# A change to a kernel

A Trainium2 kernel in Tile. Each change is traced through the code before it is run; then its result is given, and at the end why.

## The inputs

From the reference program:

~~~python
D_MODEL = 2048
BATCH = 1
SEQ = 256
DEPTH = 2
N_MIXERS = 2
N_MLSTM = (DEPTH + 1) // 2
N_GDN = DEPTH // 2
CHUNK = 64
EPS = 1e-6
ML_H = 4
ML_DV = D_MODEL // ML_H
ML_DQK = ML_DV // 2
GATE_SOFTCAP = 15.0
GK_H = 16
GV_H = 32
GD_K = 128
GD_V = 128
CONV_K = 4
MEM_LEN = 256
XA_H = 4
XA_DH = 128
D_FF = 4 * D_MODEL
ML_SPLITS = np.cumsum([ML_H * ML_DQK, ML_H * ML_DQK, ML_H * ML_DV, ML_H * ML_DV, ML_H]).tolist()
ML_IN = 2 * ML_H * ML_DQK + 2 * ML_H * ML_DV + 2 * ML_H
GDN_QKV = 2 * GK_H * GD_K + GV_H * GD_V
GDN_SPLITS = np.cumsum([GDN_QKV, GV_H * GD_V, GV_H]).tolist()
GDN_IN = GDN_QKV + GV_H * GD_V + 2 * GV_H
kernel_name = "hybrid_mlstm_gdn_memxattn_sandwich"
_drawn_inputs = setup_inputs
def setup_inputs(seed: int = 0) -> dict:
    key = jax.random.key(seed)
    ks = jax.random.split(key, 24)
    f32 = jnp.float32
    def nrm(k, shape, fan_in):
        return jax.random.normal(k, shape, f32) * (fan_in ** -0.5)
    def gain(k, shape):
        return 1.0 + 0.02 * jax.random.normal(k, shape, f32)
    dt = jnp.exp(jax.random.uniform(ks[20], (N_GDN, GV_H), f32) * (math.log(0.1) - math.log(0.001)) + math.log(0.001))
    return {
        "x": jax.random.normal(ks[0], (BATCH, SEQ, D_MODEL), f32),
        "mem": jax.random.normal(ks[1], (BATCH, MEM_LEN, D_MODEL), f32),
        "norm_g": gain(ks[2], (DEPTH, 6, D_MODEL)),
        "mem_norm_g": gain(ks[3], (D_MODEL,)),
        "w_mem_kv": nrm(ks[4], (D_MODEL, 2 * XA_H * XA_DH), D_MODEL),
        "w_xq": nrm(ks[5], (DEPTH, D_MODEL, XA_H * XA_DH), D_MODEL),
        "w_xo": nrm(ks[6], (DEPTH, XA_H * XA_DH, D_MODEL), XA_H * XA_DH),
        "w_up": nrm(ks[7], (DEPTH, D_MODEL, D_FF), D_MODEL),
        "w_down": nrm(ks[8], (DEPTH, D_FF, D_MODEL), D_FF),
        "mlstm_w_in": nrm(ks[9], (N_MLSTM, D_MODEL, ML_IN), D_MODEL),
        "mlstm_b_gates": jnp.concatenate([0.1 * jax.random.normal(ks[10], (N_MLSTM, ML_H), f32),
                                          3.0 + 3.0 * jax.random.uniform(ks[11], (N_MLSTM, ML_H), f32)], axis=-1),
        "mlstm_head_g": gain(ks[12], (N_MLSTM, ML_H * ML_DV)),
        "mlstm_w_out": nrm(ks[13], (N_MLSTM, ML_H * ML_DV, D_MODEL), ML_H * ML_DV),
        "gdn_w_in": nrm(ks[14], (N_GDN, D_MODEL, GDN_IN), D_MODEL),
        "gdn_conv_w": nrm(ks[15], (N_GDN, CONV_K, GDN_QKV), CONV_K),
        "gdn_a_log": jnp.log(jax.random.uniform(ks[16], (N_GDN, GV_H), f32, 1.0, 16.0)),
        "gdn_dt_bias": dt + jnp.log(-jnp.expm1(-dt)),
        "gdn_norm_g": gain(ks[17], (N_GDN, GD_V)),
        "gdn_w_out": nrm(ks[18], (N_GDN, GV_H * GD_V, D_MODEL), GV_H * GD_V),
    }
def setup_inputs(seed=0):
    import zlib
    import numpy as np
    out = dict(_drawn_inputs(seed))
    spreads = {}
    factors = {}
    for name, (base, spread) in spreads.items():
        noise = np.random.default_rng([zlib.crc32(name.encode()), seed]).standard_normal(out[name].shape)
        drawn = base * np.exp(spread * noise) if base else spread * noise
        out[name] = __import__('jax').numpy.asarray(drawn.astype(out[name].dtype))
    for name, factor in factors.items():
        out[name] = (out[name] * factor).astype(out[name].dtype)
    return out
~~~

## The kernel

This version passes the check below. Parts that the changes do not touch are left out, as marked.

~~~python
from contextlib import ExitStack
import concourse.bass as bass
from concourse import mybir
from concourse.masks import make_identity
from concourse._compat import with_exitstack
F32 = mybir.dt.float32
F32R = mybir.dt.float32r
AF = mybir.ActivationFunctionType
ALU = mybir.AluOpType
AX = mybir.AxisListType
PSUM = bass.MemoryType.PSUM
P = 128
T = 256
D = 2048
KB = D // P
UK = 4
UN = 512
EPS = 1e-6
ML_H, ML_DQK, ML_DV = 4, 256, 512
CAP = 15.0
GV_H, GK_H = 32, 16
GDN_QKV, GDN_Z = 8192, 4096
XA_H, XA_DH = 4, 128
D_FF = 8192
NQ = 8
FQ = D_FF // NQ
FK = FQ // P
FULL = (1, 2, 3, 4, 5)
URGENT = 200
COL_MEM, COL_HEAD, COL_GDN, COL_CONV = 192, 208, 224, 256
SOLVE_FROM = 6
class Weights:
    def __init__(self, tc, ctx, ahead, bufs):
        self.nc, self.tc = tc.nc, tc
        self.raw = ctx.enter_context(tc.tile_pool(name="wraw", bufs=bufs[0]))
        self.hi = ctx.enter_context(tc.tile_pool(name="whi", bufs=bufs[1]))
        self.lo = ctx.enter_context(tc.tile_pool(name="wlo", bufs=bufs[2]))
        self.plan, self.ready, self.ahead, self.done, self.taken = [], [], ahead, 0, 0
        self.first, self.splits, self.n_pair = 0, None, 0
    def add(self, key, w, k0, kn, n0, nn, tall=False):
        kk, un = (kn, P) if tall else (UK * P, UN)
        for n in range(n0, n0 + nn, un):
            w_n = min(un, n0 + nn - n)
            for k in range(k0, k0 + kn, kk):
                self.plan.append((key, w[k : min(k + kk, k0 + kn), n : n + w_n], None))
    def add_pair(self, key, w, k0, n0, parts, whole):
        src = w[k0 : k0 + 2 * P, n0 : n0 + 2 * UN]
        self.plan += [(key, src, (part, whole)) for part in parts]
    def begin_pair(self, key, src, part, whole):
        nc, i = self.nc, self.done
        nf = 4 if part else 3
        if part == 0:
            self.n_pair += 1
            if whole:
                raw = self.rawp.tile([P, UK, UN], F32, tag=f"xs{self.n_pair % 2}", name=f"rawp{i}")
                rows_ = [raw[:, 0:2, :], raw[:, 2:4, :]]
            else:
                rows_ = [self.raw.tile([P, 2, UN], F32, tag="raw", name=f"raw{i}_{r}") for r in range(2)]
            for r in range(2):
                nc.sync.dma_start(rows_[r], src[r * P : (r + 1) * P, :].rearrange("p (b n) -> p b n", b=2))
            self.rows, self.sums = (rows_, raw if whole else None), []
        (rows_, raw), sums = self.rows, self.sums
        hi, lo = [], []
        def split():
            ht = self.hi.tile([P, UK, UN], F32R, tag="hi", name=f"hi{i}")
            lt = self.lo.tile([P, UK, UN], F32R, tag="lo", name=f"lo{i}")
# ... lines 67 to 76 left out
            t = self.tsum.tile([P, UK, UN], F32, tag="tsum", name=f"tsum{i}")
# ... lines 78 to 93 left out
    def begin(self, place=None):
        nc = self.nc
        if self.done == len(self.plan):
            return []
        key, src, part = self.plan[self.done]
        if part is not None:
            return self.begin_pair(key, src, *part)
        k, n = src.shape
        kb, i = k // P, self.done
        un = UN * UK // kb
        hi, lo, tiles, halves = [], [], [], []
        def take_tiles():
            if place:
                for j in range(kb):
                    for to, t in zip((hi, lo), place(j)):
                        to.append(t)
                return
            tiles.append(self.hi.tile([P, kb, un], F32R, tag="hi", name=f"hi{i}"))
            tiles.append(self.lo.tile([P, kb, un], F32R, tag="lo", name=f"lo{i}"))
            for to, t in zip((hi, lo), tiles):
                to += [t[:, j, :] for j in range(kb)]
        hb = kb // 2
        for k0 in range(0, kb, hb):
            raw = self.raw.tile([P, hb, un], F32, tag="raw", name=f"raw{i}_{k0}")
            nc.sync.dma_start(raw[:, :, :n], src[k0 * P : (k0 + hb) * P, :].rearrange("(kb p) n -> p kb n", p=P))
            def split(follow=None, k0=k0, raw=raw):
                if k0 == 0:
# ... lines 121 to 142 left out
    def prefetch(self, n):
        while self.done < min(len(self.plan), self.taken + n):
            for half in self.begin():
                with self.tc.high_priority(offset=self.first):
                    ins = half()
                if self.splits is not None and ins:
                    self.splits.append(ins[1])
    def take(self, key, ahead=None):
        self.prefetch(ahead or self.ahead)
        k, hi, lo, kb, n = self.ready[self.taken]
        assert k == key, (k, key)
        self.ready[self.taken] = None
        self.taken += 1
        return hi, lo, kb, n
@with_exitstack
def trunk(ctx: ExitStack, tc, x, mem, norm_g, mem_norm_g, w_mem_kv, w_xq, w_xo, w_up, w_down,
# ... lines 159 to 161 left out
    V, S, G, PE = nc.vector, nc.scalar, nc.gpsimd, nc.tensor
    const = ctx.enter_context(tc.tile_pool(name="const", bufs=1))
    ws = Weights(tc, ctx, ahead=3, bufs=(4, 3, 3))
    ws.rawp = const
    acts = ctx.enter_context(tc.tile_pool(name="acts", bufs=1))
    tmp = ctx.enter_context(tc.tile_pool(name="tmp", bufs=2))
    small = ctx.enter_context(tc.tile_pool(name="small", bufs=2))
    ps = ctx.enter_context(tc.tile_pool(name="ps", bufs=1, space=PSUM))
# ... lines 170 to 178 left out
    for l in range(2):
# ... lines 180 to 195 left out
        for c in range(NQ - 1):
            for f in range(FK):
                ws.add("up", w_up[l], 0, D, (c + 1) * FQ + f * P, P, tall=True)
                if c in FULL:
                    ws.add_pair("down2", w_down[l], c * FQ + f % 4 * 2 * P, f // 4 * 2 * UN, (0, 1), c > 0)
                else:
                    ws.add_pair("down2", w_down[l], c * FQ + f // 2 * 2 * P, 0, (f % 2,), c > 0)
            if c not in FULL:
                ws.add("down", w_down[l], c * FQ, FQ, 2 * UN, D - 2 * UN)
        ws.add("down", w_down[l], D_FF - FQ, FQ, 0, D)
    ident = const.tile([P, P], F32, name="ident")
    make_identity(nc, ident)
    ones = const.tile([P, P], F32, name="ones")
    G.memset(ones, 1.0)
    warm = const.tile([P, 1], F32, name="warm")
    eps_t = const.tile([P, 1], F32, name="eps_t")
    G.memset(eps_t, EPS)
    def mask(m, op, mult):
        G.memset(m, 1.0)
        G.affine_select(out=m, in_=m, compare_op=op, fill=0.0, base=0, pattern=[[mult, P]], channel_multiplier=-mult)
        return m
    masks, tri_gt = const.tile([P, 2, P], F32, name="masks"), const.tile([P, P], F32, name="tri_gt")
    tri_lt, tri_le = mask(masks[:, 0, :], ALU.is_gt, 1), mask(masks[:, 1, :], ALU.is_ge, 1)
    mask(tri_gt, ALU.is_gt, -1)
    def behind(ins, *others):
        for o in others:
            tc.add_manual_dep(ins.ins, o.ins.name, mybir.DependencyInfo(
                mybir.DependencyClass.NoSync, mybir.DependencyReason.DATA), reason="issue order")
    cols = const.tile([P, 512], F32, name="cols")
    rows = acts.tile([P, 4, P], F32, tag="h15", name="rows")
    mrows = small.tile([KB, P], F32, tag="mrows", bufs=1, name="mrows")
# ... lines 227 to 229 left out
    bg = const.tile([P, 8], F32, name="bg")
# ... lines 231 to 233 left out
    def gain(l, s, kb):
        c = (l * 6 + s) * 16 + kb
        return cols[:, c : c + 1]
    def psum(name):
        return ps.tile([P, 512], F32, tag="ps", bufs=3, name=name)
    def acc(name):
        return ps.tile([P, 512], F32, tag="acc", bufs=5, name=name)
    def t256(name, bufs=4):
        return tmp.tile([P, T], F32, tag="t256", bufs=bufs, name=name)
# ... lines 243 to 256 left out
    class Rms:
        def __init__(self, name, n=4):
            self.ss, self.name, self.n = small.tile([P, 2, n], F32, tag=f"ss{n}{name}", name="ss" + name), name, n
        def add(self, src, t, c):
            if self.n == 4:
                junk = tmp.tile([P, 512], F32, tag="pair", bufs=3, name="junk")
            else:
                junk = acts.tile([P, 1024], F32, tag="y0", name="junk")
            return S.activation(junk, src, AF.Square, accum_out=self.ss[:, t, c : c + 1])
        def sums(self):
            r = small.tile([P, 2], F32, tag="s" + self.name, name="s" + self.name)
            V.tensor_reduce(r, self.ss, AX.X, ALU.add)
            return r
        def rstd(self):
            r = self.sums()
            rsqrt(r, r, 1.0 / D, eps_t)
            return r
    def split_into(dst, src, scale=None):
        if scale is None:
            a = S.copy(dst[:, 0:T], src)
            return a, V.tensor_tensor(dst[:, T:], src, dst[:, 0:T], ALU.subtract)
        a = S.activation(dst[:, 0:T], src, AF.Copy, scale=scale)
        return a, V.scalar_tensor_tensor(dst[:, T:], src, scale, dst[:, 0:T], ALU.mult, ALU.subtract)
    def add_square(sums, src, first, eng):
        if first:
            S.activation(sums, src, AF.Square)
        else:
            sq = t256("sq")
            S.activation(sq, src, AF.Square)
            eng.tensor_tensor(sums, sums, sq, ALU.add)
    def token_sums(parts, name):
        p_ = psum(name)
        for i, s_ in enumerate(parts):
            for t in range(2):
                PE.matmul(p_[:, 2 * t : 2 * t + 2], s_[:, t * P : (t + 1) * P], ones[:, 0:2], start=(i == 0 and t == 0),
                          stop=(i == len(parts) - 1), skip_group_check=True)
        return p_[:, 0:4:2]
    def rsqrt(dst, src, scale, bias):
        S.activation(dst, src, AF.Sqrt, bias=bias, scale=scale)
        V.reciprocal(dst, dst)
    def spread(dst, col0, col1):
        for t, c in enumerate((col0, col1)):
            PE.matmul(dst[:, t * P : (t + 1) * P], c.to_broadcast([P, P]), ident, start=True, stop=True)
    class Bank:
        def __init__(self, t, wide):
            self.t, self.wide = t, wide
    def extra_unit(tag, t0):
        def place(j):
            if not isinstance(tag, str):
                return [tag.tile([P, 384], F32R, name=f"xw{i}{j}") for i in range(2)]
            return [acts.tile([P, UN], F32R, tag=f"{tag}{t0 + 4 * i + j}", name=f"xw{tag}{i}{j}") for i in range(2)]
        return ws.begin(place)
# ... lines 309 to 389 left out
    def prod_few(key, srcs):
        hi, _, nk, n = ws.take(key)
        a = acc(key)
        for k in range(nk):
            PE.matmul(a[: 2 * n], hi[k][:, : 2 * n], srcs[k][:, :], start=(k == 0), stop=(k == nk - 1))
        d = join(Bank(a, True), key, 2 * n)
        two = small.tile([2 * n, n], F32, tag="two" + key, bufs=1, name="two" + key)
        V.tensor_tensor(two, ident[: 2 * n, 0:n], ident[: 2 * n, n : 2 * n], ALU.add)
        p_ = psum(key + "p")
        for t in range(2):
            PE.matmul(p_[:, t * n : (t + 1) * n], d[: 2 * n, t * P : (t + 1) * P], two, start=True, stop=True)
        return p_[:, 0 : 2 * n].rearrange("p (t n) -> p t n", t=2)
    def prod_tok(key, srcs, n_ch, evac, after=None, post=None, start=None, free=None, split=False):
        nk = len(srcs)
        steps = [(c, k) for c in range(n_ch) for k in range(0, nk, UK)]
        accs, units, end = {}, {}, [None]
        def fetch(i):
            c, k = steps[i]
            if k == 0:
                if start:
                    start(c)
                for t in range(2):
                    accs[c, t] = acc(f"{key}{c}_{t}")
            units[i] = ws.take(key, 2 if i == 0 and nk == UK else None)
        def run(i, t, j0=0, j1=UK):
            c, k = steps[i]
            hi, lo, kb, n = units[i]
            a = accs[c, t]
            for j in range(j0, j1):
                kk = k + j
                sh, sl = srcs[kk][:, t * P : (t + 1) * P], srcs[kk][:, T + t * P : T + (t + 1) * P]
                PE.matmul(a, sh, hi[j], start=(kk == 0), stop=False)
                PE.matmul(a, sh, lo[j], start=False, stop=False)
                end[0] = PE.matmul(a, sl, hi[j], start=False, stop=(kk == nk - 1))
        def done(i, t):
            c, k = steps[i]
            if k + UK == nk:
                evac(c, t, accs[c, t])
# ... lines 428 to 479 left out
    def new_x():
        return [const.tile([P, D], F32, tag=f"xs{t}", name=f"xs{t}") for t in range(2)]
    xt, x_d = new_x(), tc.dram_tile([2, P, D], F32, name="x_d")
    class Chunk:
        def __init__(self, c):
            self.c = c
        def __getitem__(self, at):
            p, t, s_ = at
            lo = s_.start or 0
            hi = UN if s_.stop is None else s_.stop
            return xt[t][p, self.c * UN + lo : self.c * UN + hi]
    xk = [Chunk(c) for c in range(4)]
    def park(i):
        t, c = divmod(i, 2)
        x_ = xt[t][:, c * 1024 : (c + 1) * 1024]
        S.copy(x_[:1, 0:1], x_[:1, 0:1])
        nc.gpsimd.dma_start(x_d[t, :, c * 1024 : (c + 1) * 1024], x_)
    def unpark():
        xt[:] = new_x()
        for t in range(2):
            nc.gpsimd.dma_start(xt[t], x_d[t])
    def new_h(n=KB):
        return [acts.tile([P, 2 * T], F32R, tag=f"h{k}", name=f"h{k}") for k in range(n)]
    def new_u(n=KB):
        return [acts.tile([P, 2 * T], F32R, tag=f"u{k}", name=f"u{k}") for k in range(n)]
    def spread_sb(r, name):
        p_ = psum(name)
        spread(p_, r[:, 0:1], r[:, 1:2])
        b = acts.tile([P, T], F32, tag="rb", bufs=2, name="rb")
        S.copy(b, p_[:, 0:T])
        return b
    class Scales:
        def __init__(self, rstd, name):
            self.rstd, self.name, self.made = rstd, name, None
        def _make(self):
            if self.made is None:
                r = self.rstd()
                self.made = (r, spread_sb(r, self.name + "_rb"))
            return self.made
        tok = property(lambda self: self._make()[0])
        row = property(lambda self: self._make()[1])
    class Post:
        def __init__(self, l, s, nxt, bias=None, warm=False, early=False, gains=True):
            self.l, self.s, self.nxt, self.bias, self.g, self.r = l, s, nxt, bias, {}, {}
            self.warm, self.added, self.last_a, self.last_v, self.first = warm, None, None, None, None
            self.y = [acts.tile([P, 2, 512], F32, tag=f"y{c}", name=f"y{c}") for c in range(4)]
            self.rms, self.pre, self.h = Rms("post"), {}, [None] * KB
            self.early, self.more, self.y3 = early, None, {}
            for ch in range(4 if early else 2 if gains else 0):
                self.load_gain(ch)
        def load_gain(self, ch):
            if self.early:
                self.g[ch] = acts.tile([P, 512], F32, tag=f"u{12 + ch}", name=f"g{ch}")
            else:
                self.g[ch] = tmp.tile([P, 512], F32, tag="gain", name=f"g{ch}")
            src = norm_g[self.l : self.l + 1, self.s, ch * 512 : (ch + 1) * 512]
            (nc.gpsimd if self.early else nc.sync).dma_start(self.g[ch], src.to_broadcast([P, 512]))
        def add(self, ch, t, a, first):
            d = self.y[ch][:, t, :]
            return S.copy(d, a) if first else V.tensor_tensor(d, a, d, ALU.add)
        def take(self, ch, t, a, plus=False):
# ... lines 541 to 547 left out
            if ch == 2:
                p_ = self.pre[t] = small.tile([P, 1], F32, tag=f"pre{t}", name="pre")
# ... lines 550 to 552 left out
            if ch == 3:
                r = self.r[t] = small.tile([P, 1], F32, tag=f"rpost{t}", name="rpost")
# ... lines 555 to 558 left out
                if not self.nxt:
                    self.y3[t] = tmp.tile([P, 512], F32, tag="pair", bufs=3, name="y3")
# ... lines 561 to 572 left out
        def later(self, ins):
            if self.first:
                behind(ins, self.first)
        def residual(self, ch, t):
            x_, y_ = xk[ch][:, t, :], self.y3[t] if ch == 3 and self.y3 else self.y[ch][:, t, :]
            return V.scalar_tensor_tensor(x_, y_, self.r[t], x_, ALU.mult, ALU.add)
        def act(self, ins):
            if self.last_a and ins is not self.last_a:
                behind(ins, self.last_a)
            self.last_a = ins
        def vec(self, ins):
            if self.last_v and ins is not self.last_v:
                behind(ins, self.last_v)
            self.last_v = ins
        def half(self, ch, t):
            banks = [psum(f"lth{ch}") for _ in range(2)]
            for i in (0, 2, 1, 3):
                PE.transpose(banks[i // 2][:, i % 2 * P : (i % 2 + 1) * P], xk[ch][:, t, i * P : (i + 1) * P], ident)
            for i in (0, 2, 1, 3):
                kb = ch * 4 + i
                if t == 0:
                    self.h[kb] = acts.tile([P, 2 * T], F32R, tag=f"h{kb}", name=f"h{kb}")
                g_, d, s_ = gain(*self.nxt, kb), self.h[kb], banks[i // 2][:, i % 2 * P : (i % 2 + 1) * P]
                self.act(S.activation(d[:, t * P : (t + 1) * P], s_, AF.Copy, scale=g_))
                self.vec(V.scalar_tensor_tensor(d[:, T + t * P : T + (t + 1) * P], s_, g_, d[:, t * P : (t + 1) * P],
                                                ALU.mult, ALU.subtract))
        def both(self, ch):
            self.h[ch * 4 : ch * 4 + 4] = [acts.tile([P, 2 * T], F32R, tag=f"h{kb}", name=f"h{kb}")
                                           for kb in range(ch * 4, ch * 4 + 4)]
            for a, v in feed(xk[ch], ch, self.h, lambda k: gain(*self.nxt, k), every=True):
                self.act(a)
                self.vec(v)
        def square(self, half, t):
            self.act(self.x_rms.add(xt[t][:, half * 1024 : (half + 1) * 1024], t, half))
        def split(self, half):
            self.order(*half(self.order))
        def order(self, a, v):
            self.act(a)
            self.vec(v)
        def ahead(self):
            self.half(0, 0)
        def advance(self):
            if self.added:
                self.vec(self.added)
            self.half(1, 0)
            self.x_rms = Rms("x", 2)
            return self
# ... lines 620 to 653 left out
    kv = kv_stack.enter_context(tc.tile_pool(name="kv", bufs=1))
    kmT = kv.tile([P, XA_H, T], F32, name="kmT")
    vm = kv.tile([P, 2, 512], F32, name="vm")
    mtok = [acts.tile([P, 2, 512], F32, tag=f"y{c}", name=f"mtok{c}") for c in range(4)]
    mrms, xrms = Rms("mem"), Rms("x")
    def load(dst, src, c):
        return nc.sync.dma_start(dst[c], src[0, :, c * 512 : (c + 1) * 512].rearrange("(t p) d -> p t d", p=P))
    def squares(rms, tok, c, after):
        for t in range(2):
            behind(rms.add(tok[c][:, t, :], t, c), after)
    first = []
# ... lines 665 to 674 left out
    small_d(bg, mlstm_b_gates[0:1].to_broadcast([P, 8]))
    def warm_up(n, other=None):
        for _ in range(n):
            m = PE.matmul(idle[:, 0:P], ident, ones, start=True, stop=True)
            if other:
                behind(m, other)
        return m
# ... lines 682 to 686 left out
    def columns(i0, i1):
        cps = psum("cps")
        for i in range(i0, i1):
            PE.transpose(cps[:, i * P : (i + 1) * P], rows[:, i, :], ident)
        V.tensor_copy(cols[:, i0 * P : i1 * P], cps[:, i0 * P : i1 * P])
    mh, h0 = new_u(), new_h(15)
    last = []
    def chain(a, v):
        if last:
            behind(a, last[0])
            behind(v, last[1])
        last[:] = a, v
    def load_x(c):
        behind(V.memset(xk[c][:1, 0, 0:1], 0.0), splits[2 * c + 5])
        for t in range(2):
            nc.sync.dma_start(xk[c][:, t, :], x[0, t * P : (t + 1) * P, c * 512 : (c + 1) * 512])
    def mem_chunk(c, other=None):
        banks = [psum(f"mtp{c}") for _ in range(2)]
        for i in range(4):
            for t in range(2):
                m = PE.transpose(banks[i % 2][:, i // 2 * T + t * P : i // 2 * T + (t + 1) * P],
                                 mtok[c][:, t, i * P : (i + 1) * P], ident)
                if other:
                    behind(m, other)
        for i in range(4):
            k = c * 4 + i
            chain(*split_into(mh[k], banks[i % 2][:, i // 2 * T : (i // 2 + 1) * T], cols[:, COL_MEM + k : COL_MEM + k + 1]))
            if i % 2:
                chain(*first.pop(0)())
                splits.append(last[1])
        return m
    def next_chunk(u, other):
        if u == 3:
            return None
        if u:
            squares(mrms, mtok, u - 1, last[0])
        if u < 2:
            first.extend(ws.begin())
        return mem_chunk(u + 1, other)
    splits = []
    ws.splits = splits
# ... lines 728 to 733 left out
    h0 += [acts.tile([P, 2 * T], F32R, tag="h15", name="h15")]
    def x_chunk(c):
        a = feed(xk[c], c, h0, lambda k: gain(0, 0, k))[0]
        if c < 2:
            load_x(c + 2)
            squares(mrms, mtok, c + 2, a)
        else:
            squares(xrms, xk, c - 2, a)
    rm = []
    def ev_vm(c, t, a):
        if t == 0:
            rm.append(mrms.rstd())
        S.activation(vm[:, t, :], a, AF.Copy, scale=rm[0][:, t : t + 1])
# ... lines 747 to 749 left out
    V.tensor_tensor(kmT, kmT, rm_b[:, None, :].to_broadcast([P, XA_H, T]), ALU.mult)
    nc.gpsimd.dma_start(km_d, kmT.rearrange("p h m -> p (h m)"))
    nc.gpsimd.dma_start(vm_d, vm.rearrange("p m d -> p (m d)"))
    kv_stack.close()
    todo = [(2, 0), (2, 1), (3, 0), (3, 1)]
    def x_rest(c):
        if todo:
            k, t = todo.pop(0)
            xrms.add(xk[k][:, t, :], t, k)
    def mlstm(sc, h, rms, before):
        rs = Scales(rms.rstd, "ml")
        qk = [acts.tile([P, 2, T], F32, tag=f"u{f}", name=f"qk{f}") for f in range(8)]
        def ev_q(f, a):
            d = join(a, "q")
            V.scalar_tensor_tensor(qk[f][:, 0, :], d, ML_DQK ** -0.5, rs.row, ALU.mult, ALU.mult)
        def ev_k(f, a):
            d = join(a, "k")
            V.tensor_tensor(qk[f][:, 1, :], d, rs.row, ALU.mult)
        prod_feat("q", h, 8, ev_q, before=before)
        prod_feat("k", h, 8, ev_k)
        gz = small.tile([P, 2, 8], F32, tag="gz", name="gz")
# ... lines 771 to 773 left out
        th = small.tile([P, 2, 8], F32, tag="gz2", name="th")
        S.activation(th, gz, AF.Tanh, scale=1.0 / CAP)
        ig, e, u, um, lf = (small.tile([P, 2, 4], F32, tag=f"mg{i}", name=f"mg{i}") for i in range(5))
# ... lines 777 to 785 left out
        for hd in range(ML_H):
            l0 = sc.tile([P, T], F32, tag="l0", name="l0")
            l1 = sc.tile([P, P], F32, tag="l1", name="l1")
# ... lines 789 to 796 left out
            dm = sc.tile([P, 3, P], F32, tag="dm", name="dm")
# ... lines 798 to 807 left out
            pm_ = sc.tile([P, 3, P], F32, tag="pm", bufs=4, name="pm")
# ... lines 809 to 811 left out
        for hd in range(ML_H):
            for t, blks in ((0, (0,)), (1, (2, 1))):
                for i, b in enumerate(blks):
                    c = (hd * 2 + t) * 2
                    PE.matmul(dp[:, c : c + 2], pm[hd][:, b, :], ones[:, 0:2], start=(i == 0), stop=(i == len(blks) - 1))
        rd = sc.tile([P, 8], F32, tag="rd", bufs=1, name="rd")
        nd = sc.tile([P, 8], F32, tag="nd", bufs=1, name="nd")
# ... lines 819 to 823 left out
        num = [acts.tile([P, 4, T], F32, tag=f"y{k}", name=f"num{k}") for k in range(4)]
        def head_out(hd):
            hs = sc.tile([P, T], F32, tag="hs", name="hs")
# ... lines 827 to 836 left out
            cb = sc.tile([P, 2], F32, tag="cb", name="cb")
# ... lines 838 to 848 left out
        def ev_v(c, t, a):
            if t == 0:
                vs[c] = sc.tile([P, 2, 512], F32, tag="v", name="v")
            S.activation(vs[c][:, t, :], a, AF.Copy, scale=rs.tok[:, t : t + 1])
            if t == 1:
                head_out(c)
        prod_tok("v", h, 4, ev_v)
        y = new_u()
        def ev_o(f, a):
            d = join(a, "o")
            V.tensor_tensor(d, d, rs.row, ALU.mult)
            S.activation(d, d, AF.Sigmoid)
            V.tensor_tensor(d, d, num[f // 4][:, f % 4, :], ALU.mult)
            split_into(y[f], d)
        prod_feat("o", h, KB, ev_o)
        return y, Post(0, 1, (0, 2))
    def out_proj(key, y, post, free, plus=False, more=None):
        post.more = more
        prod_tok(key, y, 4, lambda ch, t, a: post.take(ch, t, a, plus), post=post, free=free)
        return post.advance()
    def cross(sc, l, lead):
        h, rms = lead.h, lead.x_rms
        rs = small.tile([P, 2], F32, tag="rs", name="rs")
        kmT = sc.tile([P, XA_H, T], F32, bufs=1, name="kmT")
        nc.gpsimd.dma_start(kmT.rearrange("p h m -> p (h m)"), km_d)
        vm = sc.tile([P, 2, 512], F32, bufs=1, name="vm")
        nc.gpsimd.dma_start(vm.rearrange("p m d -> p (m d)"), vm_d)
        prs, sums, soft, then = [], [], [], {}
        def scales(c):
            if c == 3:
                rt = rms.rstd()
                V.tensor_scalar(rs, rt, XA_DH ** -0.5, None, ALU.mult)
                S.activation(warm, rt[:, 0:1], AF.Exp)
        def ev_q(f, b):
            qT = sc.tile([P, T], F32, tag="xq", name="xq")
# ... lines 884 to 888 left out
            mx = small.tile([P, 2], F32, tag="mx", name="mx")
            V.tensor_reduce(mx, sp.rearrange("p (t m) -> p t m", t=2), AX.X, ALU.max)
            V.scalar_tensor_tensor(mx, mx, -1.0, rs, ALU.mult, ALU.mult)
            pr = sc.tile([P, 2, T], F32, tag="pr", bufs=4, name="pr")
            sm = small.tile([P, 2], F32, tag="sm", name="sm")
# ... lines 894 to 904 left out
        def attend(f):
            tp = psum("xt")
            for m in range(2):
                for t in range(2):
                    PE.transpose(tp[:, m * T + t * P : m * T + (t + 1) * P], prs[f][:, t, m * P : (m + 1) * P], ident)
            prT = sc.tile([P, 2, T], F32, tag="prT", name="prT")
            S.copy(prT, tp.rearrange("p (m t) -> p m t", m=2))
            op = psum("xop")
            for m in range(2):
                PE.matmul(op[:, 0:T], vm[:, m, f * P : (f + 1) * P], prT[:, m, :], start=(m == 0), stop=(m == 1))
            return split_into(o[f], op[:, 0:T])
        done = [attend(f) for f in range(XA_H - 1)]
        prod_tall("xq", h, 1, lambda f, a: ev_q(XA_H - 1, a), ahead=1, then=then)
        for halves, others in ((lead.units[1][1:], soft[0]), (ws.begin(), done[1])):
            for half in halves:
                for ins, other in zip(half(), others):
                    behind(ins, other)
        attend(XA_H - 1)
        S.sqrt(warm, sums[-1][:, 0:1])
        return out_proj("xo", o, Post(l, 3, (l, 4), warm=True, early=True), (("h", 8), ("u", 4)))
    def mlp_bias(rms):
        s2 = small.tile([P, 2], F32, tag="s2", name="s2")
        V.tensor_scalar(s2, rms.sums(), 1.0 / D, EPS, ALU.mult, ALU.add)
        V.scalar_tensor_tensor(s2, s2, EPS, s2, ALU.mult, ALU.mult)
        return s2
    class Half:
        made, late = 0, []
        def __init__(self, mp, par, combine, by_dma=True):
            self.mp, self.combine, self.by_dma, self.forms = mp, combine, by_dma, []
            self.u = [acts.tile([P, 2 * T], F32R, tag=f"u{par * FK + k}", name=f"u{par * FK + k}") for k in range(FK)]
        def evac(self, f, b):
            if f % 4 == 0:
                self.full = self.mp.tile([P, 4, T], F32, tag="u32", bufs=2, name="u32")
# ... lines 938 to 941 left out
            if self.by_dma:
                nc.gpsimd.dma_start(full, h_, accum_op=ALU.add)
                Half.flush(a)
            else:
                V.tensor_tensor(full, full, h_, ALU.add)
            Half.late.append((self, f, self.full))
            if not self.by_dma and not (self.combine and f >= FK // 2):
                Half.flush()
        @classmethod
        def flush(cls, other=None):
            for half, f, all_ in cls.late:
                full = all_[:, f % 4, :]
                a = S.activation(full, full, AF.Relu)
                if other:
                    behind(a, other)
                S.activation(full, full, AF.Square)
                split_into(half.u[f], full)
                if half.combine and f % 4 == 3:
                    half.combos(f // 4, all_)
            cls.late = []
        def combos(self, half, all_):
            a = all_.rearrange("p (j i) (t x) -> p j i t x", j=2, t=2)
            (a11, a21), (a12, a22) = ([a[:, :, i, t, :] for t in range(2)] for i in range(2))
            s_ = self.mp.tile([P, 4, 2, P], F32, tag="ssum", name="ssum")
            i = self.made % 3
            h_, l_ = (acts.tile([P, 4, 2, P], F32R, tag=f"y{2 + n}", name=f"s{n}") if i == 2 else
                      self.mp.tile([P, 4, 2, P], F32R, tag=f"s{n}{i}", name=f"s{n}") for n in range(2))
            Half.made += 1
            V.tensor_tensor(s_[:, 0], a21, a22, ALU.add)
            V.tensor_tensor(s_[:, 2], a11, a21, ALU.subtract)
            V.tensor_tensor(s_[:, 1], s_[:, 0], a11, ALU.subtract)
            V.tensor_tensor(s_[:, 3], a12, s_[:, 1], ALU.subtract)
            S.copy(h_, s_)
            V.tensor_tensor(l_, s_, h_, ALU.subtract)
            self.forms.append((h_, l_))
        def form(self, i, j):
            h_, l_ = self.forms[j // 2]
            return h_[:, i, j % 2, :], l_[:, i, j % 2, :]
        def block(self, k, t):
            u = self.u[k]
            return u[:, t * P : (t + 1) * P], u[:, T + t * P : T + (t + 1) * P]
    def mlp(l, lead):
        mp_stack = ExitStack()
        mp = ws.tsum = mp_stack.enter_context(tc.tile_pool(name="mp", bufs=1))
        h = lead.h
        Half.made = 0
        cur = Half(mp, 0, True, False)
        prod_feat("up", h, FK, cur.evac, lead=lead)
        sums_d = tc.dram_tile([15, P, 512], F32, name="sums_d")
        post, kept = None, None
        written = set()
        def store(i, n, st):
            known = [k in written for k in range(i, i + n)]
            written.update(range(i, i + n))
            for k, m in ((0, n),) if len(set(known)) == 1 else ((k, 1) for k in range(n)):
                nc.gpsimd.dma_start(sums_d[i + k : i + k + m].rearrange("a p n -> p a n"), st[:, k : k + m, :],
                                    **(dict(accum_op=ALU.add) if known[k] else {}))
        def keep(i, tiles, tag=None):
            n = len(tiles)
            if tag:
                st = acts.tile([P, 2, 512], F32, tag=tag, name="kept")
            else:
                st = tmp.tile([P, 1, 512], F32, tag="pair", bufs=3, name="kept")
            for q, b in enumerate(tiles):
                S.copy(st[:, q, :], b)
            store(i, n, st)
        def keep_group(g, banks, part):
            if kept:
                for i in ((0, 1, 2), (3, 4, 5, 6))[part]:
                    V.tensor_tensor(kept[i], banks[i], kept[i], ALU.add)
            elif part == 0:
                keep(7 * g, banks[:2], "y0")
                keep(7 * g + 2, banks[2:3])
            else:
                keep(7 * g + 3, banks[3:5], "y1")
                keep(7 * g + 5, banks[5:6])
                keep(7 * g + 6, banks[6:7])
        def fetch(g):
            c11, c21, c12, m5 = (post.y[2 * g + ch][:, t, :] for ch in range(2) for t in range(2))
            if g:
                m1, m6, m7 = (tmp.tile([P, 512], F32, tag="pair", bufs=3, name=f"m{i}") for i in range(3))
            else:
                two = mp.tile([P, 2, 512], F32, tag="ssum", name="m16")
                m1, m6, m7 = two[:, 0, :], two[:, 1, :], tmp.tile([P, 512], F32, tag="gain", name="m7")
            k_ = [m1, c11, c12, m5, m6, m7, c21]
            for i, d in enumerate(k_):
                nc.gpsimd.dma_start(d, sums_d[7 * g + i])
            return k_
        def combine(k_):
            m1, c11, c12, m5, m6, m7, c21 = k_
            for d, a, b, op in ((m6, m6, m1, ALU.add), (m7, m7, m6, ALU.add), (c11, c11, m1, ALU.add),
                                (c12, c12, m6, ALU.add), (c12, c12, m5, ALU.add), (m5, m5, m7, ALU.add),
                                (c21, m7, c21, ALU.subtract)):
                V.tensor_tensor(d, a, b, op)
        def keep_plain(ch, t, a):
            st = tmp.tile([P, 1, 512], F32, tag="pair", bufs=3, name="kept")
            if (ch, t) == (0, 1):
                S.activation(st[:, 0, :], a, AF.Copy, scale=-1.0)
            else:
                S.copy(st[:, 0, :], a)
            i = {(0, 0): 8, (1, 0): 9, (0, 1): 13, (1, 1): 14}[ch, t]
            store(i, 1, st)
        for c in range(NQ - 1):
            full, end = c in FULL, c == NQ - 2
            nxt = Half(mp, (c + 1) % 2, not end, not end)
            if end:
                post = Post(l, 5, (1, 0) if l == 0 else None, gains=False)
            for f in range(FK):
# ... lines 1050 to 1058 left out
                if end and f == 0:
                    plain, kept = fetch(1), fetch(0)
                if end and f == 5:
                    combine(plain)
                    d = post.y[3][:, 1, :]
                    m = tmp.tile([P, 512], F32, tag="pair", bufs=3, name="m")
                    nc.gpsimd.dma_start(m, sums_d[14])
                    V.tensor_tensor(d, d, m, ALU.add)
                g, j, parts = (f // 4, f % 4, (0, 1)) if full else (0, f // 2, (f % 2,))
                if j == 0 and parts[0] == 0:
                    banks = [acc(f"m{i}") for i in range(5)] + [psum(f"m{i}") for i in range(5, 7)]
                for part in parts:
# ... lines 1071 to 1077 left out
                    for i in range(nf):
                        (sh, sl), a = lhs[i], banks[to[i]]
                        PE.matmul(a, sh, hi[i], start=(j == 0), stop=False)
                        PE.matmul(a, sh, lo[i], start=False, stop=False)
                        PE.matmul(a, sl, hi[i], start=False, stop=(j == FK // 2 - 1))
                    if j == FK // 2 - 1:
                        keep_group(g, banks, part)
            if end:
                combine(kept)
                for ch in range(2):
                    post.load_gain(ch)
            if end:
                unpark()
            if not full:
                Half.flush()
                prod_tok("down", cur.u, 2, lambda ch, t, a: post.add(ch + 2, t, a, False) if end else
                         keep_plain(ch, t, a))
            cur = nxt
# ... lines 1096 to 1100 left out
        def last(ch, t, a):
            post.take(ch, t, a, True)
            if ch == 3:
                for i in range(4):
                    post.residual(i, t)
                    (nc.sync if i % 2 else nc.scalar).dma_start(out[0, t * P : (t + 1) * P, i * 512 : (i + 1) * 512],
                                                                xk[i][:, t, :])
        prod_tok("down", u, 4, last, split=True)
    def softplus(z, n):
        a, e, u, m, r = (acts.tile([P, 2, n], F32, tag=f"u{8 + i}", name="sp_" + nm) for i, nm in enumerate("aeumr"))
# ... lines 1111 to 1123 left out
    def gdn(g0, lead):
# ... lines 1125 to 1134 left out
        nrk = g0.tile([P, 2, GK_H], F32, name="nrk")
        bq = g0.tile([P, 2, GK_H], F32, name="bq")
        def conv(ch, a, dst):
            pad = gp.tile([P, 3 + T], F32, tag="pad", bufs=4, name="pad")
            G.memset(pad[:, 0:3], 0.0)
            d = join(a, "cv")
            padded.append(V.tensor_tensor(pad[:, 3:], d, rs.row, ALU.mult))
            w = [cols[:, COL_CONV + j * 64 + ch : COL_CONV + j * 64 + ch + 1] for j in range(4)]
            c = t256("cv")
            S.activation(c, pad[:, 3:], AF.Copy, scale=w[3])
            for j in range(3):
                V.scalar_tensor_tensor(c, pad[:, j : j + T], w[j], c, ALU.mult, ALU.add)
            S.activation(dst, c, AF.Silu)
        vts, padded, steps = {}, [], {3: 12, 4: 8, 5: 6, 6: 6}
        def prod_v(c):
            vts[c] = [acts.tile([P, 2, T], F32, tag=f"u{c % 2 * 2 + i}", name=f"vT{c}_{i}") for i in range(2)]
            return prod_tall("gv", h, 4, lambda f, a: conv(32 + c * 4 + f, a, vts[c][f // 2][:, f % 2, :]),
                             wide=c not in steps)
        def store_v(c):
            for t in range(2):
                vp = psum("vp")
                for f in range(4):
                    PE.transpose(vp[:, f * P : (f + 1) * P], vts[c][f // 2][:, f % 2, t * P : (t + 1) * P], ident)
                o_ = acts.tile([P, 512], F32, tag=f"u{14 + t}", name=f"v4_{c}_{t}")
                S.copy(o_, vp)
                nc.gpsimd.dma_start(v_d[c, :, t, :], o_)
        gp_stack = ExitStack()
        gp = gp_stack.enter_context(tc.tile_pool(name="gp", bufs=1))
        with tc.tile_pool(name="gd1", bufs=1) as sc:
            dtb = sc.tile([P, 32], F32, name="dtb")
            nc.scalar.dma_start(dtb, gdn_dt_bias[0:1].to_broadcast([P, 32]))
            na = sc.tile([P, 32], F32, name="na")
            nc.scalar.dma_start(na, gdn_a_log[0:1].to_broadcast([P, 32]))
            z = sc.tile([P, 2, 64], F32, name="ab_z")
            def gates():
# ... lines 1170 to 1174 left out
                lnb = sc.tile([P, 2, 32], F32, name="lnb")
                V.tensor_scalar(lnb, z[:, :, 0:32], -1.0, None, ALU.mult)
                g = sc.tile([P, 2, 32], F32, name="g")
# ... lines 1178 to 1184 left out
                cumr = acts.tile([32, 2 * P], F32, tag="u13", name="cumr")
                V.tensor_copy(cumr, p_[0:32, P : 3 * P])
                nc.gpsimd.dma_start(g_d, cumr)
                sufb = sc.tile([P, 32], F32, name="sufb")
                V.tensor_tensor(sufb, p_[:, 0:32], lnb[:, 0, :], ALU.add)
                cum = sc.tile([P, 2, 32], F32, name="cum")
                V.tensor_copy(cum, p_[:, 32:96].rearrange("p (t h) -> p t h", t=2))
                cml = sc.tile([P, 2, 32], F32, name="cml")
# ... lines 1193 to 1195 left out
            def load_rows(grp):
                rows_of[grp] = []
                for tt in range(2):
                    r_ = acts.tile([P, 4, P], F32, tag=f"u{8 + grp % 2 * 2 + tt}", name="grow")
                    src = g_d[grp * 4 : grp * 4 + 4, tt * P : (tt + 1) * P]
                    nc.gpsimd.dma_start(r_, src.unsqueeze(0).to_broadcast([P, 4, P]))
                    rows_of[grp].append(r_)
            def decays(grp):
                dm = [acts.tile([P, 2, 3, P], F32, tag=f"y{grp % 2 * 2 + i}", name="gdm") for i in range(2)]
# ... lines 1205 to 1218 left out
            def prod_q(c):
                def ev(f, a):
                    if f == 0:
                        qks[c] = [acts.tile([P, 2, T], F32, tag=f"u{(c % 2) * 4 + i}", name=f"gqk{c * 4 + i}")
                                  for i in range(4)]
                    conv(c * 4 + f, a, qks[c][f][:, 1, :])
                if c:
                    prod_tall("gq", h, 4, ev, wide=True)
                else:
                    prod_feat("gq", h, 4, ev, lead=lead)
                    behind(S.activation(na, na, AF.Exp), lead.last_a)
            def prod_k(c):
                prod_tall("gk", h, 4, lambda f, a: conv(16 + c * 4 + f, a, qks[c][f][:, 0, :]), wide=True)
            def norms(c):
                sp = psum("l2")
                for i in range(4):
                    sq = acts.tile([P, 2, T], F32, tag=f"u{12 + i % 2}", name="l2sq")
# ... lines 1236 to 1241 left out
                rk = sc.tile([P, 2, 4], F32, tag="rk", bufs=2, name="rk")
# ... lines 1243 to 1246 left out
            def pairs(grp):
                dm = decays(grp)
                at = g0.tile([P, 6, 4, P], F32, tag="at", name="at")
                for kh in range(2):
                    i = grp % 2 * 2 + kh
                    t_, rk = qks[grp // 2][i], rks[grp // 2]
                    gm = sc.tile([P, 2, 3, P], F32, tag="gm", bufs=2, name="gm")
# ... lines 1254 to 1262 left out
                    for v2 in range(2):
                        hh = kh * 2 + v2
                        V.tensor_tensor(at[:, :, hh, :].rearrange("p (a b) i -> p a b i", a=2), gm,
                                        dm[kh][:, v2, :, :][:, None, :, :].to_broadcast([P, 2, 3, P]), ALU.mult)
                nc.gpsimd.dma_start(at_d[grp], at)
                for tt in range(2):
                    base = (tt * GV_H + grp * 4) * 2
                    for b in range(4):
                        r_ = slice(b * 32, b * 32 + 32)
                        nc.gpsimd.dma_start(a_d[base : base + 8, b % 2].rearrange("(g c) j i -> c j g i", c=2)[b // 2],
                                            at[r_, tt, :, r_])
            def early_z(c):
                def ev(ch, t, a):
                    o_ = acts.tile([P, 512], F32, tag=f"u{14 + t}", name="zst")
                    S.activation(o_, a, AF.Silu, scale=rs.tok[:, t : t + 1])
                    nc.gpsimd.dma_start(z_d[c, :, t, :], o_)
                prod_tok("gz", h, 1, ev)
            for c in range(4):
# ... lines 1281 to 1295 left out
            rkt = sc.tile([32, P], F32, name="rkt")
            V.tensor_scalar(rkt, p_[:32, 0:P], -1.0, None, ALU.mult)
            for v2 in range(2):
                nc.gpsimd.dma_start(rk_d[:, v2, :], rkt)
        with tc.tile_pool(name="gd2", bufs=1) as sc:
            def solve():
                rki = sc.tile([P, 2, 1, 32], F32, name="rki")
                nc.gpsimd.dma_start(rki, rk_d.rearrange("r v (c i) -> (r v c) i", c=2))
                tm = sc.tile([P, 2, 32, 32], F32, name="tm")
                tn = [acts.tile([P, 32, 32], F32, tag=f"y{2 + i}", name="tnt") for i in range(2)]
                clear = G.memset(tm, 0.0)
                G.memset(tm.rearrange("p s c i -> p s (c i)")[:, :, 0:1024:33], 1.0)
                work = g0.tile([P, 2560], F32, tag="at", name="solve_w")
                am = work[:, 0:2048].rearrange("p (s j i) -> p s j i", s=2, j=32)
                pv = work[:, 2048:].rearrange("p (s c) -> p s c", s=2)
                d_ = nc.gpsimd.dma_start(work[:, 0:2048], a_d.rearrange("p s j i -> p (s j i)"))
                behind(clear, d_)
                after = yield
# ... lines 1314 to 1338 left out
        with tc.tile_pool(name="gd3", bufs=1) as sc:
            tfs = [sc.tile([P, 2, 4, P], F32, name=f"tf{i}") for i in range(2)]
            tns = [sc.tile([P, 2, 4, 64], F32, name=f"tn{i}") for i in range(2)]
# ... lines 1342 to 1344 left out
            ab = g0.tile([P, 6, 4, P], F32, tag="at", name="ab")
            half = [slice(c2 * 64, c2 * 64 + 64) for c2 in range(2)]
            vs, zss = {}, {}
            def load(grp):
                vs[grp] = sc.tile([P, 2, 512], F32, tag="vt", bufs=2, name="vt")
# ... lines 1350 to 1360 left out
            def load_ab(grp, i):
                if grp < GV_H // 4:
                    nc.gpsimd.dma_start(ab[:, i * 3 : i * 3 + 3], at_d[grp][:, i * 3 : i * 3 + 3])
            def load_z(grp):
                if 4 <= grp < GV_H // 4:
                    zss[grp] = sc.tile([P, 2, 512], F32, tag="zs", name="zs")
                    nc.gpsimd.dma_start(zss[grp], z_d[grp - 4])
            def together(m, first):
                if first:
                    behind(m, first)
                return first or m
            def core(grp, zs, ys):
# ... lines 1373 to 1413 left out
                na_ = tmp.tile([P, 512], F32, tag="pair", bufs=3, name="na")
# ... lines 1415 to 1441 left out
                ss = sc.tile([P, 2, 4], F32, tag="ss", bufs=2, name="ss")
                for tt in range(2):
# ... lines 1444 to 1449 left out
                    sq = tmp.tile([P, 4, P], F32, tag="pair", bufs=3, name="osq")
# ... lines 1451 to 1473 left out
            def gate(g4):
                zs = acts.tile([P, 2, 512], F32, tag=f"y{g4 % 2}", name="zs")
                prod_tok("gz", h, 1, lambda ch, t, a: S.activation(zs[:, t, :], a, AF.Silu, scale=rs.tok[:, t : t + 1]))
                return zs
# ... lines 1478 to 1487 left out
            def later(ch):
                core(4 + ch, zss.pop(4 + ch), y2[ch * 4 : ch * 4 + 4])
# ... lines 1490 to 1492 left out
    for l in range(2):
        if l == 0:
            with tc.tile_pool(name="ml", bufs=2) as sc:
                y, post = mlstm(sc, h0, xrms, x_rest)
        else:
            ws.first = 400
            with tc.tile_pool(name="g0", bufs=1) as g0:
                y, post = gdn(g0, lead)
            ws.first = 0
        with tc.tile_pool(name="wx", bufs=1) as wx:
            key, free = (("g_out", (("u", 8), ("u", 0))), ("m_out", (("h", 8), ("u", 0))))[l == 0]
            lead = out_proj(key, y, post, free, l == 1, wx)
            with tc.tile_pool(name="xa", bufs=2) as sc:
                lead = cross(sc, l, lead)
        lead = mlp(l, lead)
_INS = ["x", "mem", "norm_g", "mem_norm_g", "w_mem_kv", "w_xq", "w_xo", "w_up", "w_down", "mlstm_w_in",
        "mlstm_b_gates", "mlstm_head_g", "mlstm_w_out", "gdn_w_in", "gdn_conv_w", "gdn_a_log", "gdn_dt_bias",
        "gdn_norm_g", "gdn_w_out"]
def kernel(**inputs):
# ... lines 1512 to 1517 left out
    for name in _INS:
        a = np.ascontiguousarray(inputs[name])
        arrays[f"in_{name}"] = a
        args.append(nc.dram_tensor(f"in_{name}", a.shape, mybir.dt.from_np(a.dtype), kind="ExternalInput").ap())
    args.append(nc.dram_tensor("out_x", inputs["x"].shape, F32, kind="ExternalOutput").ap())
# ... lines 1523 to 1527 left out
~~~

## The check

Each version is built for the chip and then run in the instruction-level simulator with its race detector on. The run must end, and the outputs must be finite and agree with the reference within bounds. A version can fail by a data race, a semaphore race, a deadlock, NaN or inf, wrong values, a read of memory that it has not written, or a refusal by the build. The simulator fills memory that was never written with NaN and refuses most reads of bytes that still belong to an earlier tile. Tile gives a tile its slot at its first write; tiles of one tag take their slots in the order in which the code first writes them, while other ready work may be reordered; a deadlock over slots is found when the kernel is built.

## Change 1, to the kernel above

~~~diff
--- before.py
+++ after.py
@@ -25,7 +25,7 @@
 NQ = 8
 FQ = D_FF // NQ
 FK = FQ // P
-FULL = (1, 2, 3, 4, 5)
+FULL = (0, 1, 2, 3, 4, 5)
 URGENT = 200
 COL_MEM, COL_HEAD, COL_GDN, COL_CONV = 192, 208, 224, 256
 SOLVE_FROM = 6
~~~

### Trace

1. One hunk: `FULL = (1, 2, 3, 4, 5)` gains a leading 0.
   - The plan loop `for c in range(NQ - 1)` changes its entries for c=0.
   - `mlp` uses it through `full, end = c in FULL, c == NQ - 2`, and from that `g, j, parts`, `if not full:` and the stores to `sums_d`.
   - Tags touched at c=0: raw, hi, lo, tsum, y0, y1, pair, and PSUM tags acc and ps. No shape or constant changes.

2. Plan against consumption at c=0. The plan now gives, per f, one `up` tall unit and `add_pair("down2", ..., (0, 1), c > 0)` with rows `f % 4 * 256` and columns `f // 4 * 1024`. For f=0, 3, 4, 7 the (row, column) origins are (0,0), (768,0), (0,1024), (768,1024). The consumer sets `(f // 4, f % 4, (0, 1))`, which is the same order. The `down` entries vanish with `if c not in FULL`, and the consumer's `prod_tok("down", ...)` sits under `if not full`. Do the keys drift at `assert k == key`? No: both sides test the same tuple.

3. Staging at c=0. `whole` is still `c > 0`, so False, and the two rows come from tag raw (4 slots). Part 0 allocates them and part 1 reuses `self.rows`, as happened before with an `up` unit between the parts. The xs tags stay untouched while x may still be in them. No new slot user appears. The body of `begin_pair` is partly left out.

4. Are the operand forms ready sooner than needed? Before, j = f // 2 needed `forms[1]` at f=4; now j = f % 4 needs it at f=2. The first Half has `by_dma=False, combine=True`, so f=4..7 stay in `late`. The next Half has `by_dma` True, and its first `evac` runs `Half.flush(a)`, which flushes all four and calls `combos(1, ...)` at f=7. Whether that call lies before the f=2 products depends on omitted lines of `mlp`; c=1..5 need the same: f=7 of one Half is flushed by the first evac of the following Half. No contradiction is printed.

5. PSUM at c=0. `banks` is five acc plus two ps tiles, taken at j=0 part 0: now at f=0 and f=4. `keep_group` copies banks 0–2 after part 0 and 3–6 after part 1 at j=3, so every bank of g=0 has a reader before g=1 takes it. Eight banks in total stand behind the tags, leaving one ps slot for `up`. This closes on the counts 5+3.

6. Stores to `sums_d`, which has 15 rows. For c=0, g=0: `keep(0, two)`, `keep(2, one)`, `keep(3, two)`, `keep(5, one)`, `keep(6, one)`, so rows 0..6. For g=1: rows 7..13 by the same calls at 7*g. `written` is empty beforehand, so these are plain writes; at c=1 every row is known, so each store accumulates. At c=5 rows 0..13 hold six contributions. The mixed-known case of `store` no longer occurs. Row 13 used to begin as minus the plain product, to suit `c21 = m7 - c21`; now the group's own form supplies it. The formulas for rows 0..13 stay consistent.

7. Who writes row 14? The maximum index from `keep_group` is 7*1+6 = 13. The only other writer is `keep_plain`, with `(1, 1): 14`. It is called in `prod_tok("down", cur.u, 2, lambda ... post.add(...) if end else keep_plain(...))` under `if not full`. The chunks not full are now only c=6, where `end` is True, so the lambda calls `post.add`. `keep_plain` never runs, for either layer.

8. Is row 14 still read? At c=6, f=5 the lines `nc.gpsimd.dma_start(m, sums_d[14])` and `V.tensor_tensor(d, d, m, ALU.add)` are unconditional. In the old plan c=0 wrote row 14 first. Now the tile created by `tc.dram_tile([15, P, 512], F32, name="sums_d")` has no writer for its row 14 before this load. In layer 0 this is 128×512 words of DRAM that this tile never received.

9. Remaining effect: `d` is `post.y[3][:, 1, :]`, the columns 1536..2047 of tokens 128..255. Unwritten memory is NaN in the simulator, so any value let through would also reach `post.take` and the residual. The fetches of rows 0..13 by `fetch(1)` and `fetch(0)` all have writers from step 6.

10. Forecast: queue keys, PSUM turnover and the fourteen group sums hold together, but the fifteenth row lost its only writer while its load remained. This is certain on every schedule and met first in layer 0 at c=6, f=5, as a load of never-written DRAM. A NaN report downstream is the nearest alternative name for the same event.

Verdict before the run: it reads memory that it has not written, or goes out of bounds (chance of passing: 3 in 100).

### Result

The version produced NaN or inf.

~~~text
NonfiniteError: sums_d_5192 has 65536 nan elements, 100%
~~~

## Trying a fix

Steps 7 and 8 found it: the 65536 nan elements, 100% of the `sums_d` view read, are 128×512, exactly `sums_d[14]`. With no plain product at c=0 that addend is empty, so its load and add must go; zero-filling the row would only add nothing.

~~~diff
--- before.py
+++ after.py
@@ -1061,8 +1061,4 @@
                 if end and f == 5:
                     combine(plain)
-                    d = post.y[3][:, 1, :]
-                    m = tmp.tile([P, 512], F32, tag="pair", bufs=3, name="m")
-                    nc.gpsimd.dma_start(m, sums_d[14])
-                    V.tensor_tensor(d, d, m, ALU.add)
                 g, j, parts = (f // 4, f % 4, (0, 1)) if full else (0, f // 2, (f % 2,))
                 if j == 0 and parts[0] == 0:
~~~

Rows 0 to 13 have writers at c=0, and `combine(plain)` already leaves the last block of the six full chunks in `post.y[3][:, 1, :]`; c=6 then adds its plain product. Both layers share the code. The patch takes one `pair` tile away and adds none. The pair count at c=0 goes from 4 to 8, keeping the `xs` parity. Remaining risks are rounding from one more combined chunk and a hazard in left-out lines after c=6. Chance of passing: 88 in 100.

The patched version passed the check.

The pass confirms that, without the load and add of row 14, the outputs agree within bounds; the patched version was not run on a chip. It cures the fault and keeps 0 in `FULL`. It adds no order and gives up only a load whose partial sum no longer exists. `keep_plain` and the fifteenth row of `sums_d` are now dead and could go too. The `xs` parity argument in the forecast rests partly on left-out lines, which the pass does not prove one by one.

## Why change 1 failed

The rule comes from the code: a load from `sums_d` needs a store to the same row before it, and the load and add of a row that stands for a partial sum may be dropped only when that sum is no longer formed or is already added elsewhere.

Before the change the plain product at c = 0 stored row 14 through `keep_plain`, and that store protected the unconditional load. A chip would be harmed (not run): whatever bytes the DRAM held would be added into `post.y[3][:, 1, :]`, and the code discards nothing.

The trace in hindsight. The cause was reached; the check reported it as NaN, which step 10 had kept as "the nearest alternative name for the same event", while the verdict named a read of memory not written. Steps 7 and 8 decided it, and both hold. Step 4 rested on left-out lines of `mlp` for the order of `combos(1, ...)` against the first products, and step 3 on the left-out body of `begin_pair`; the pass of the patched version, which keeps c = 0 full, shows no fault from either.

To carry over. When a constant moves a loop trip from one branch to another, list every buffer row the abandoned branch wrote and check that each row still read later has a writer, especially where the later load is unconditional.
